# A change to a kernel

A Trainium2 kernel in raw Bass. Each change is traced through the code before it is run; then its result is given, and at the end why.

## The inputs

From the reference program:

~~~python
D_MODEL = 1024
BATCH = 1
SEQ = 512
DEPTH = 1
HEAD_DIM = 64
ATTN_HEADS = 8
ATTN_KV_HEADS = 2
ATTN_GROUP = ATTN_HEADS // ATTN_KV_HEADS
RET_HEADS = 8
ATTN_WIDTH = ATTN_HEADS * HEAD_DIM
KV_WIDTH = ATTN_KV_HEADS * HEAD_DIM
RET_WIDTH = RET_HEADS * HEAD_DIM
MIX_WIDTH = ATTN_WIDTH + RET_WIDTH
IN_PROJ = ATTN_WIDTH + 2 * KV_WIDTH + 4 * RET_WIDTH
WINDOW = 128
BLOCK = 128
RET_CHUNK = 128
ROPE_THETA = 10000.0
D_FF = -(-8 * D_MODEL // (3 * 256)) * 256
EPS = 1e-6
NEG_INF = -1e30
D_FF_2 = 2816
MLSTM_HEADS = 4
MLSTM_DQK = 128
MLSTM_DV = 256
MLSTM_CHUNK = 64
CONV_WIDTH = 4
FOX_HEADS = 16
FOX_DH = 64
FOX_BLOCK = 128
N_MOD = 9
MLSTM_QK = MLSTM_HEADS * MLSTM_DQK
MLSTM_V = MLSTM_HEADS * MLSTM_DV
FOX_W = FOX_HEADS * FOX_DH
MIX_SPLITS = (MLSTM_QK, MLSTM_QK, MLSTM_V, MLSTM_V, MLSTM_HEADS, MLSTM_HEADS, FOX_W, FOX_W, FOX_W, FOX_HEADS, D_MODEL, D_MODEL)
MIX_WIDTH_2 = 2 * MLSTM_QK + 2 * MLSTM_V + 2 * MLSTM_HEADS + 3 * FOX_W + FOX_HEADS + 2 * D_MODEL
def setup_inputs(seed=0):
    out = dict(first_inputs(seed))
    for name, value in second_inputs(seed + 1).items():
        if name != "x":
            out[name + "_2"] = value
    return out
def setup_inputs(seed=0):
    import zlib
    import numpy as np
    out = dict(_drawn_inputs(seed))
    spreads = {}
    factors = {'attn_norm_w': 2.814,
     'q_norm_w': 8.0,
     'k_norm_w': 8.0,
     'attn_sink': 8.0,
     'ret_norm_w': 6.735,
     'ffn_norm_w': 4.19,
     'b_ada_2': 4.579,
     'ffn1_norm_g_2': 8.0,
     'mix_norm_g_2': 8.0,
     'conv_b_2': 64.0,
     'mlstm_norm_g_2': 64.0,
     'fox_q_norm_g_2': 8.0,
     'fox_k_norm_g_2': 8.0,
     'ffn2_norm_g_2': 8.0,
     'conv_w_2': 8.0}
    for name, (base, spread) in spreads.items():
        noise = np.random.default_rng([zlib.crc32(name.encode()), seed]).standard_normal(out[name].shape)
        drawn = base * np.exp(spread * noise) if base else spread * noise
        out[name] = __import__('jax').numpy.asarray(drawn.astype(out[name].dtype))
    for name, factor in factors.items():
        out[name] = (out[name] * factor).astype(out[name].dtype)
    return out
~~~

## The kernel

This version passes the check below. Parts that the changes do not touch are left out, as marked.

~~~python
from contextlib import ExitStack
import numpy as np
import concourse.bass as bass
from concourse import mybir
F32 = mybir.dt.float32
F32R = mybir.dt.float32r
BF16 = mybir.dt.bfloat16
ALU = mybir.AluOpType
ACT = mybir.ActivationFunctionType
AX = mybir.AxisListType
P = 128
S = 512
D = 1024
KC = D // P
NB = S // P
DH = 64
FF = 2816
FC = FF // P
HALF = FC // 2
WC = KC * P
DC = HALF * P
EPS = 1e-6
NEG = -1e30
AH = 8
# ... lines 25 to 33 left out
N_ATT, N_RET, N_OUT, N_FF, N_DOWN = 6, 16, 8, 2 * FC, 16
N_MLSTM, N_FOX, N_MERGE = 6 * MH, 24, 32
SLAB = {}
# ... lines 37 to 41 left out
    SLAB[_name], TILE[_name] = _n, _q
# ... lines 43 to 57 left out
def build(nc, x_in, cols_in, const_in, rel_in, w_in, wd_in, ada_in, c_in, gates_in, out):
    ctx = ExitStack()
    with ctx:
        def sb(name, shape, dt=F32, scope=ctx):
            return scope.enter_context(nc.sbuf_tensor(name, shape, dt))
        sems = {}
        def sem(name):
            if name not in sems:
                sems[name] = ctx.enter_context(nc.semaphore(name))
            return sems[name]
        def primed(count):
            return count + 1
# ... lines 70 to 72 left out
        raw = sb("raw", [P, 2, DC])
        whi = sb("whi", [P, 2, DC], F32R)
        wlo = sb("wlo", [P, 2, DC], F32R)
# ... lines 76 to 79 left out
        ident = sb("ident", [P, P])
        ones = sb("ones", [P, P])
        blk = sb("blk", [P, P])
        identb = sb("identb", [P, P], BF16)
        ge = sb("ge", [P, P])
        geb = sb("geb", [P, P], BF16)
        leb = sb("leb", [P, P], BF16)
        ssum = sb("ssum", [P, S])
        sqn = sb("sqn", [P, 2, S])
        rstd = sb("rstd", [P, S])
        tmp = (sqn[:, 0, :], sqn[:, 1, :], ssum[:])
        gates_raw = sb("gates_raw", [P, KC * 96])
# ... lines 92 to 97 stand in the diff
        acth = sb("acth", [P, FC, S], F32R, ffs)
        actl = sb("actl", [P, FC, S], F32R, ffs)
        gsil = sb("gsil", [P, 2, S], F32, ffs)
        aprod = sb("aprod", [P, 2, S], F32, ffs)
        adaw = sb("adaw", [P, 2, D], F32, ffs)
        crow = sb("crow", [P, D], F32, ffs)
# ... lines 104 to 114 left out
        cos = sb("cos", [P, S], F32, abs_)
        sin = sb("sin", [P, S], F32, abs_)
        rot = sb("rot", [P, P], F32, abs_)
        leconst = sb("leconst", [P, P], F32, abs_)
        rraw = sb("rraw", [P, 2, S], F32, abs_)
        rsq = sb("rsq", [P, S], F32, abs_)
        rr = sb("rr", [P, S], F32, abs_)
        rt = sb("rt", [P, 2, S], F32, abs_)
# ... lines 123 to 129 left out
        vraw = sb("vraw", [P, S], F32, abs_)
        vtok = sb("vtok", [P, NB, P], F32, abs_)
        prob = sb("prob", [P, 2, S], F32, abs_)
        pT = sb("pT", [P, 2, S], F32, abs_)
# ... lines 134 to 196 left out
        bank = [ctx.enter_context(nc.psum_tensor(f"bank{i}", [P, S], F32)) for i in range(8)]
        proj = bank[0:2]
        def c1(name, i=0, rows=slice(0, P)):
            if isinstance(i, int):
                return col[rows, COL[name] + i:COL[name] + i + 1]
            return col[rows, bass.ds(i + COL[name], 1)]
        def chunk(t, m):
            flat = t[:].rearrange("p c s -> p (c s)") if len(t.shape) == 3 else t
            return flat[:, m * S:m * S + S] if isinstance(m, int) else flat[:, bass.ds(m * S, S)]
        BESIDE = (((0, 0, 7),), ((0, 7, 8), (1, 0, 3), 0, (1, 3, 5)), ((1, 5, 8), (2, 0, 2), 1, (2, 2, 3)), ((2, 3, 6), 2, (2, 6, 8)))
        RET_BESIDE = (((0, 0, 8),), ((1, 0, 6),), ((1, 6, 8), (2, 0, 4)), ((2, 4, 8),))
        QT = 1 + AH // 2
# ... lines 209 to 213 left out
            lo, hi = keys(k // 2)
            return (hi - lo + 1) * P
        FIRST = {1: "ff0", 2: "ff1", 3: "mlstm", 4: "ff2"}
        NORM = (1, 2, 4)
        def chunk_free(r, c):
# ... lines 219 to 224 stand in the diff
            for name in PRIMED:
                sp.sem_inc(sem(name), 1)
            def load(n, s, src, width):
                if not isinstance(n, int) or n >= 2:
                    sp.wait_ge(sem("w_lo"), primed(n - 1))
                sp.dma_start(raw[:, s, 0:width], src).then_inc(sem(f"raw_in{s}"), 16)
            def downs_before(n0):
                return sum(N_DOWN for d in ("down0", "down1", "down2") if SLAB[d] < n0)
            def load_wide(i, per, n0, k):
                n = n0 - downs_before(n0) + k
                src = w_in[n] if i is None else w_in[bass.ds(i * per + n, 1)].rearrange("a p n -> (a p) n")
                load(n0 + k if i is None else i * per + (n0 + k), (n0 + k) % 2, src, WC)
            def wide_loop(n0, pairs):
                with sp.Fori(0, pairs) as i:
                    for k in range(2):
                        load_wide(i, 2, n0, k)
            def load_down(run, i, k):
                load(i * 2 + (SLAB[f"down{run}"] + k), k % 2,
                     wd_in[bass.ds(i * 2 + (run * N_DOWN + k), 1)].rearrange("a p n -> (a p) n"), DC)
            def down_loop(run, first=0):
                with sp.Fori(0, N_DOWN // 2 - first) as i:
                    for k in range(2):
# ... lines 247 to 265 stand in the diff
                    sp.dma_start(crow[:], c_in).then_inc(sem("c_in"), 16)
                load_wide(None, 4, SLAB["ff0"], s)
            def load_ada(i, r0, s):
                sp.wait_ge(sem("ada_acc"), primed(i * 4 + (r0 + max(s - 1, 0))))
                sp.dma_start(adaw[:, s % 2, :], ada_in[bass.ds(i * 4 + (r0 + s), 1)].rearrange("a p n -> (a p) n")
                             ).then_inc(sem(f"ada_in{s % 2}"), 16)
            with sp.Fori(0, ADA0) as i:
                for s in range(4):
                    load_wide(i, 4, SLAB["ff0"] + 4, s)
                    load_ada(i, 0, s)
            wide_loop(SLAB["ff0"] + 4 * (ADA0 + 1), (N_FF - 4 * (ADA0 + 1)) // 2)
# ... lines 277 to 292 left out
            with sp.Fori(0, KC // 2) as i:
                for s in range(2):
                    sp.wait_ge(sem(f"evac{s}"), primed(i + (base + 1)))
                    sp.dma_start(out[:, bass.ds(i * (2 * S) + s * S, S)], chunk(h, i * 2 + s)).then_inc(sem("stored"), 16)
            sp.wait_ge(sem("stored"), 16 * KC)
        @block.gpsimd
        def _(pool):
            def low_loop(n0, count, width):
                with pool.Fori(0, count // 2) as i:
                    for s in range(2):
                        pool.wait_ge(sem("w_hi"), i * 2 + (n0 + s + 1))
                        nc.gpsimd.tensor_tensor(wlo[:, s, 0:width], raw[:, s, 0:width], whi[:, s, 0:width].bitcast(F32),
                                                ALU.subtract).then_inc(sem("w_lo"), 1)
            def after_norm(r):
                n = SLAB[FIRST[r]]
                if r == 3:
                    pool.wait_ge(sem("w_lo"), primed(n + 3))
                    pool.wait_ge(sem("w_hi"), n + 4)
                    nc.gpsimd.tensor_tensor(wlo[:, 1, 0:WC], raw[:, 1, 0:WC], whi[:, 1, 0:WC].bitcast(F32),
# ... lines 312 to 318 stand in the diff
            low_loop(SLAB["ff1"], 2, WC)
            after_norm(2)
            low_loop(SLAB["ff1"] + 4, N_FF - 4, WC)
            low_loop(SLAB["down1"], N_DOWN, DC)
            low_loop(SLAB["mlstm"], 2, WC)
            after_norm(3)
            low_loop(SLAB["mlstm"] + 4, SLAB["ff2"] + 2 - SLAB["mlstm"] - 4, WC)
            after_norm(4)
            low_loop(SLAB["ff2"] + 4, N_FF - 4, WC)
            low_loop(SLAB["down2"], N_DOWN, DC)
        @block.tensor
        def _(pe):
            def slab(n, s, b, uses, ih, il, chunks, first=True, last=True, ready=None, part=None):
                lo, hi = part or (0, len(chunks))
                if lo == 0:
                    pe.wait_ge(sem("w_lo"), primed(n + 1))
                if lo == 0 and first:
                    pe.wait_ge(sem(f"evac{b}"), primed(uses))
                for j in range(lo, hi):
                    k = chunks[j]
                    if ready:
                        pe.wait_ge(sem(ready[0]), primed(ready[1] + k + 1))
                    W = slice(j * P, j * P + P)
                    for a, (w, v) in enumerate(((whi, ih), (whi, il), (wlo, ih))):
                        mm = nc.tensor.matmul(proj[b][:], w[:, s, W], v[:, k, :], start=first and j == 0 and a == 0,
                                              stop=last and j == len(chunks) - 1 and a == 2, skip_group_check=True)
                if hi == len(chunks):
                    mm.then_inc(sem("mm_done"), 1)
# ... lines 347 to 358 stand in the diff
                    if j == 0:
                        pe.wait_ge(sem("z_lo"), primed(KC * r + k + 1))
                        if k == 2:
                            norm_sum(r)
                            if r > 1:
                                pe.wait_ge(sem("shifts"), r - 1)
                        if k == 4:
                            norm_sum_last(r)
                    if r > 1:
                        for a, w in enumerate((hi, lo)):
                            nc.tensor.matmul(bank[5][0:rows, at:at + 2], w(k), shs[:, r - 2, k, :], start=k == 0 and a == 0,
                                             stop=k == KC - 1 and a == 1, skip_group_check=True)
                    for a, (w, v) in enumerate(((hi, xh), (hi, xl), (lo, xh))):
                        mm = nc.tensor.matmul(dst, w(k), v[:, k, :], start=k == 0 and a == 0, stop=k == KC - 1 and a == 2,
                                              skip_group_check=True)
# ... lines 374 to 377 left out
            def unscaled_slab(r, s, dst, at, j):
                pe.wait_ge(sem("w_lo"), primed(SLAB[FIRST[r]] + s + 1))
                unscaled(r, lambda k: whi[:, s, k * P:(k + 1) * P], lambda k: wlo[:, s, k * P:(k + 1) * P], dst, at, j, "mm_done")
            def down(run):
                with pe.Fori(0, KC // 2) as i:
                    for s in range(2):
                        for f in range(2):
                            n = i * 4 + (SLAB[f"down{run}"] + 2 * s + f)
                            slab(n, f, s, i + (TILE[f"down{run}"] + s) // 2, acth, actl,
                                 range(f * HALF, f * HALF + HALF), first=f == 0, last=f == 1,
                                 ready=("act_lo", run * FC))
            def transpose_values(src, dst_bank, done):
                for b in range(NB):
                    tr = nc.tensor.transpose(dst_bank[:, b * P:(b + 1) * P], src[:, b * P:(b + 1) * P], ident[:])
# ... lines 392 to 400 stand in the diff
                W = window(2 * b)
                if b > 0:
                    pe.wait_ge(sem("probs"), t * 8 + 2 * b)
                elif t == 0:
                    pe.wait_ge(sem("rope_out"), primed(2))
# ... lines 406 to 408 left out
                for e in range(2):
                    H = slice(e * DH, e * DH + DH)
                    nc.tensor.matmul(bank[2 + e][:, 0:W], qall[H, t, b * P:(b + 1) * P], kf[H, C], start=True, stop=False, skip_group_check=True)
                for e in range(2):
                    dst = bank[2 + e]
# ... lines 414 to 417 left out
                    nc.tensor.matmul(dst[:, W:W + 1], ident[:], c1("sink", t + e * (AH // 2)), start=True, stop=True,
                                     skip_group_check=True).then_inc(sem("scores"), 1)
# ... lines 420 to 424 left out
                    pe.wait_ge(sem("rope_out"), primed(t * 2 + QT))
# ... lines 426 to 428 left out
            def win_values(t, b):
# ... lines 430 to 436 left out
                for j in range(hi - lo + 1):
                    for e in range(2):
                        H = slice(e * DH, e * DH + DH)
# ... lines 440 to 445 left out
                    pe.wait_ge(sem("rope_out"), primed(t * 2 + QT))
                else:
                    pe.wait_ge(sem("rope_part"), t * 4 + (2 * QT + 1))
                nc.tensor.matmul(bank[4][:], rot[:], rraw[:, j, :], start=True, stop=True).then_inc(sem("rope_rot"), 1)
            def ret_keys_turn(t):
                pe.wait_ge(sem("rope_out"), primed(t * 2 + (QT + 2)))
# ... lines 452 to 454 left out
            def ret_scores():
                for b in range(NB):
                    for e in range(2):
                        H, B = slice(e * DH, e * DH + DH), slice(b * P, (b + 1) * P)
# ... lines 459 to 461 left out
            def ret_states(t):
# ... lines 463 to 465 left out
                for e in range(2):
                    for b in range(NB):
                        mm = nc.tensor.matmul(kv[:, e, :, b], kz[:, b, e, :], rvtok[:, b, e * DH:e * DH + DH], start=True, stop=True,
                                              skip_group_check=True)
                mm.then_inc(sem("ret_kv"), 1)
            def ret_inner(t):
                pe.wait_ge(sem("ret_decayed"), t * 2 + 2)
                for b in range(NB):
                    for e in range(2):
                        H, B = slice(e * DH, e * DH + DH), slice(b * P, (b + 1) * P)
                        nc.tensor.matmul(bank[4][H, B], rvtok[:, b, H], prob[:, e, B], start=b == 0, stop=False, skip_group_check=True)
            def ret_cross(t):
# ... lines 478 to 480 left out
                for c in range(NB):
                    for e in range(2):
                        H, C = slice(e * DH, e * DH + DH), slice(c * P, (c + 1) * P)
                        at = 1 + e * NB * DH + c
# ... lines 485 to 491 left out
            def mixing_step(t, more=True):
                for b in range(NB):
# ... lines 494 to 506 left out
                    else:
                        for j, lo, hi in RET_BESIDE[b]:
                            wide("ret", t, 4, j, part=(lo, hi))
# ... lines 510 to 515 left out
                transpose_values(vraw, bank[4], "vT")
                wide("ret", t, 4, 3, part=(0, 5))
                ret_states(t)
                ret_inner(t)
                if more:
# ... lines 521 to 538 stand in the diff
            pe.wait_ge(sem("evac1"), primed(N_ATT // 2))
            transpose_values(vraw, bank[4], "vT")
            for t in range(AH // 2 - 1):
                mixing_step(t)
            mixing_step(AH // 2 - 1, more=False)
            for s, lo, hi in ((0, 0, 2), (0, 2, KC - 1), (1, 0, KC // 2), (0, KC - 1, KC), (1, KC // 2, KC)):
                if (s, lo) == (0, 2):
                    ret_sum(AH // 2 - 1)
                wide("out", 0, 2, s, ready=("y_lo", 0), ih=yh, il=yl, part=(lo, hi))
            with pe.Fori(0, N_OUT // 2 - 1) as i:
                for s in range(2):
                    wide("out", i, 2, s + 2, ih=yh, il=yl)
# ... lines 551 to 624 left out
            def fox_scores(t, tt, b):
# ... lines 626 to 630 left out
                for e in range(2):
                    H = slice(e * DH, e * DH + DH)
                    nc.tensor.matmul(bank[2 + e][:, 0:W], fq[H, tt, b * P:W], fk[H, tt, 0:W], start=True, stop=False,
                                     skip_group_check=True)
                for e in range(2):
                    H = slice(e * DH, e * DH + DH)
                    nc.tensor.matmul(bank[2 + e][:, 0:W], selp[H, tt, :], fsp[H, 0:W], start=False, stop=False,
                                     skip_group_check=True)
                for e in range(2):
                    nc.tensor.matmul(bank[2 + e][:, W - P:W], identb[:], leb[:], start=False, stop=True,
                                     skip_group_check=True).then_inc(sem("scores"), 1)
# ... lines 642 to 648 left out
            def fox_values(t, b):
# ... lines 650 to 653 left out
                for j in range(b + 1):
                    for e in range(2):
                        H = slice(e * DH, e * DH + DH)
# ... lines 657 to 715 left out
        def _(act):
            def split(i, per, n0, k, width):
                s = (n0 + k) % 2
                act.wait_ge(sem(f"raw_in{s}"), i * (8 * per) + ((n0 + k) // 2 * 16 + 16))
                if not isinstance(i, int) or i * per + n0 + k >= 2:
                    act.wait_ge(sem("mm_done"), i * per + (n0 + k - 1))
                nc.scalar.activation(whi[:, s, 0:width], raw[:, s, 0:width], ACT.Copy).then_inc(sem("w_hi"), 1)
# ... lines 723 to 736 left out
            def matmuls(n):
                act.wait_ge(sem("mm_done"), n)
            def square_chunk(r, m, k):
                if r > 0 or m > 1:
                    act.wait_ge(sem("ssum"), primed(m + ((KC - 1) * r - 1)))
                nc.scalar.activation(sqn[:, k, :], chunk(h, m), ACT.Square).then_inc(sem("sq"), 1)
            def inverse_root(name, i, src, dst, width):
                nc.scalar.activation(dst, src, ACT.Ln, scale=1.0 / width, bias=epsc[:]).then_inc(sem(name + "_ln"), 1)
                act.wait_ge(sem(name + "_ln"), i + 1)
                nc.scalar.activation(dst, dst, ACT.Exp, scale=-0.5).then_inc(sem(name + "_rstd"), 1)
            def z_high(r, m, weight):
                nc.scalar.activation(chunk(xh, m), chunk(h, m), ACT.Identity, scale=weight(m)).then_inc(sem("z_hi"), 1)
            def norm(r, shift=None, splits={}):
                act.wait_ge(sem("norm_sum"), primed(r + 1))
                inverse_root("norm", r, bank[6][:], rstd[:], D)
                for c in range(KC):
# ... lines 753 to 757 left out
                    if shift is None:
                        nc.scalar.activation(xh[:, c, :], tmp[c % 3], ACT.Copy).then_inc(sem("x_hi"), 1)
                        continue
                    sh = modc[:, shift * KC + c:shift * KC + c + 1]
                    nc.scalar.activation(xh[:, c, :], tmp[c % 3], ACT.Identity, bias=sh).then_inc(sem("x_hi"), 1)
            act.preload_act_table_set("natural_log_exp_and_others")
            act.wait_ge(sem("ones"), 1)
            def attn_weight(m):
                return c1("attn_norm", m)
            act.wait_ge(sem("cols_in"), 16)
            split(0, 2, 0, 0, WC)
            for c in range(KC):
# ... lines 770 to 792 stand in the diff
                if k >= 2:
                    act.wait_ge(sem("pT_ready"), t * 8 + (k - 1))
                st = stat[:, e, :]
                W = window(k) + 1
                nc.scalar.activation(prob[:, e, 0:W], bank[2 + e][:, 0:W], ACT.Exp, bias=st[:, 1:2],
                                     accum_out=st[:, 2:3]).then_inc(sem("probs"), 1)
            def win_copy(t, k):
# ... lines 800 to 802 left out
                nc.scalar.activation(pT[:, k % 2, 0:window(k)], bank[5 + k % 2][:, 0:window(k)],
                                     ACT.Copy).then_inc(sem("pT_copied"), 1)
            def ret_bands(t):
                act.wait_ge(sem("decay_log"), t * 4 + 4)
                nc.scalar.activation(band[:], band[:], ACT.Exp).then_inc(sem("decay"), 1)
            def ret_query_decays(t):
                for d in range(2):
                    at = (t * 2 + d) * P
                    nc.scalar.activation(xi[:, at:at + P], rel[:, (2 + d) * P:(3 + d) * P], ACT.Exp,
                                         scale=lgp[:, d * 4 + t:d * 4 + t + 1]).then_inc(sem("ret_consts"), 1)
            def ret_key_decays():
                for d in range(2):
                    H = slice(d * DH, d * DH + DH)
                    nc.scalar.activation(zeta[:, d * RH:(d + 1) * RH], lg[:, d * RH:(d + 1) * RH], ACT.Exp,
                                         scale=rel[:, 4 * P + d:4 * P + d + 1]).then_inc(sem("ret_consts"), 1)
# ... lines 818 to 821 left out
            def mixing_step(t, more=True, tail=True):
# ... lines 823 to 837 left out
                nc.scalar.activation(chunk(yh, t * 2), bank[7][:], ACT.Copy).then_inc(sem("y_hi"), 1)
                split(t, 4, n, 4, WC)
                act.wait_ge(sem("vT"), t + 2)
                nc.scalar.activation(rvtok[:].rearrange("p b n -> p (b n)"), bank[4][:], ACT.Copy).then_inc(sem("vtok"), 1)
                if more:
                    win_exps(t + 1, 0)
                    win_exps(t + 1, 1)
                act.preload_act_table(ACT.Silu)
                act.wait_ge(sem("evac1"), primed(t * 2 + (TILE["ret"] // 2 + 2)))
                nc.scalar.activation(rsil[:], rsil[:], ACT.Silu).then_inc(sem("ret_sil"), 1)
                split(t, 4, n, 5, WC)
                act.preload_act_table_set("natural_log_exp_and_others")
# ... lines 850 to 866 stand in the diff
            nc.scalar.activation(vtok[:].rearrange("p b n -> p (b n)"), bank[4][:], ACT.Copy).then_inc(sem("vtok"), 1)
            mixing_step(0, tail=False)
            with act.Fori(0, AH // 2 - 2) as i:
                mixing_step(i + 1)
            mixing_step(AH // 2 - 1, more=False)
            ret_roots(AH // 2 - 1)
            def square_added(r, name, i, s, weight):
                act.wait_ge(sem(f"evac{s}"), primed(i + ((TILE[name] + s) // 2 + 1)))
                square_chunk(r, i * 2 + s, s)
# ... lines 876 to 898 left out
                        act.wait_ge(sem("evac1"), primed(i * 2 + (TILE[f"ff{run}"] // 2 + 2 * i0 + jj + 1)))
# ... lines 900 to 918 left out
                act.wait_ge(sem("evac1"), primed(TILE[f"ff{run}"] // 2 + 2))
# ... lines 920 to 947 left out
            def conv_tile(hd, j, i, s):
                matmuls(i * 6 + (SLAB["mlstm"] + s + 1))
                act.wait_ge(sem("m_conv"), primed(hd * 2))
                nc.scalar.activation(qz[:, j, CONV - 1:], proj[j][:], ACT.Identity,
                                     bias=c1("b_mlstm", i * 6 + s)).then_inc(sem(f"evac{j}"), 1)
                split(i, 6, SLAB["mlstm"], s + 2, WC)
# ... lines 954 to 959 left out
            def mlstm_head(hd, more=True, first=False):
                n = SLAB["mlstm"]
                for j in range(2):
                    matmuls(hd * 6 + (n + j + 3))
                    act.wait_ge(sem("m_turned"), primed(hd * 2))
                    nc.scalar.activation(mvT[:, j, :], proj[j][:], ACT.Identity,
                                         bias=c1("b_mlstm", hd * 6 + (j + 2))).then_inc(sem(f"evac{j}"), 1)
# ... lines 967 to 980 left out
                nc.scalar.activation(so[:, 0, :], proj[0][:], ACT.Identity,
                                     bias=c1("b_mlstm", hd * 6 + 4)).then_inc(sem("evac0"), 1)
# ... lines 983 to 987 left out
                if first:
                    act.wait_ge(sem("m_cols"), 1)
                    cols = bank[6][:, 0:NB * 96].rearrange("p (b n) -> p b n", b=NB)
                    nc.scalar.activation(acol[:].rearrange("p (b n) -> p b n", b=NB), cols[:, :, 64:64 + MH],
                                         ACT.Copy).then_inc(sem("m_acols"), 1)
                    nc.scalar.activation(emmc[:].rearrange("p (n b) -> p b n", b=NB), cols[:, :, 32:32 + MH], ACT.Exp,
                                         scale=-1.0).then_inc(sem("m_acols"), 1)
                act.wait_ge(sem("m_bcast"), hd + 1)
                act.wait_ge(sem("m_nMd"), primed(hd))
                nc.scalar.activation(nM[:], bank[4][:], ACT.Copy).then_inc(sem("m_nM"), 1)
# ... lines 998 to 1002 left out
                nc.scalar.activation(so[:, 1, :], proj[1][:], ACT.Identity,
                                     bias=c1("b_mlstm", hd * 6 + 5)).then_inc(sem("evac1"), 1)
                split(hd, 6, n, 7, WC)
                mlstm_weight(hd, 2)
                mlstm_weight(hd, 3)
                act.preload_act_table(ACT.Sigmoid)
                act.wait_ge(sem("evac1"), primed(hd * 3 + (TILE["mlstm"] // 2 + 3)))
# ... lines 1010 to 1015 stand in the diff
                    spent = Dm[:, c // 2, c % 2 * DV:c % 2 * DV + DV]
                    nc.scalar.activation(spent, bank[4 + c][:, 0:DV], ACT.Square, scale=rden[:, c:c + 1],
# ... lines 1018 to 1027 stand in the diff
                    fox_tile(0, 0, 1, 1)
                for j in range(2):
                    act.wait_ge(sem("m_gated"), primed(hd * 2 + (j + 1)))
                    nc.scalar.activation(chunk(yah, hd * 2 + j), hn[:, j, :], ACT.Copy).then_inc(sem("m_yhi"), 1)
            def fox_tile(p, i, s, j, later=False):
                matmuls(i * 6 + (SLAB["fox"] + s + 1))
                act.wait_ge(sem("f_qk"), primed(p * 2))
                bias = c1("b_fox", i * 6 + s)
                nc.scalar.activation(fsq[:, j, :], proj[s % 2][:], ACT.Square, bias=bias)
                nc.scalar.activation(fraw[:, j, :], proj[s % 2][:], ACT.Identity, bias=bias).then_inc(sem(f"evac{s % 2}"), 1)
                if not later:
                    split(i, 6, SLAB["fox"], s + 2, WC)
# ... lines 1040 to 1058 left out
            def fox_values(i, s):
                matmuls(i * 6 + (SLAB["fox"] + s + 1))
                nc.scalar.activation(fvraw[:], proj[s % 2][:], ACT.Identity,
                                     bias=c1("b_fox", i * 6 + s)).then_inc(sem(f"evac{s % 2}"), 1)
# ... lines 1063 to 1067 left out
            def merge_tile(j):
                matmuls(SLAB["merge"] + j + 1)
                if j == 1:
                    nc.scalar.activation(br[:, 0, :], proj[1][:], ACT.Copy).then_inc(sem("evac1"), 1)
                else:
                    nc.scalar.activation(sg[:, j // 2, :], proj[0][:], ACT.Identity,
                                         bias=c1("b_merge", j // 2)).then_inc(sem("evac0"), 1)
# ... lines 1075 to 1119 left out
            def merge_step(i, ahead):
                n = SLAB["merge"] + 4
                for j in range(2):
                    matmuls(i * 4 + (n + 2 * j + 1))
                    act.wait_ge(sem("evac1"), primed(i * 2 + (TILE["merge"] // 2 + j + 1)))
                    nc.scalar.activation(sg[:, j, :], proj[0][:], ACT.Sigmoid,
                                         bias=c1("b_merge", i * 2 + (j + 2))).then_inc(sem("evac0"), 1)
# ... lines 1127 to 1143 left out
        def _(dve):
            V = nc.vector
            def matmuls(n):
                dve.wait_ge(sem("mm_done"), n)
            def add_square(r, m, k):
                dve.wait_ge(sem("sq"), m + (KC * r + 1))
                dve.wait_ge(sem("ssum"), primed(m + (KC - 1) * r))
                V.tensor_tensor(ssum[:], ssum[:], sqn[:, k, :], ALU.add).then_inc(sem("ssum"), 1)
# ... lines 1152 to 1158 stand in the diff
                                       ALU.subtract).then_inc(sem("z_lo"), 1)
            def norm(r, weight, shift=None, beside=None):
                def scaled(c):
                    if c >= 3:
                        dve.wait_ge(sem("x_lo"), primed(KC * (r - 1) + c - 2))
                    V.scalar_tensor_tensor(tmp[c % 3], chunk(h, c), weight(c), rstd[:], ALU.mult,
                                           ALU.mult).then_inc(sem("x_scaled"), 1)
                def low(c):
                    dve.wait_ge(sem("x_hi"), KC * (r - 1) + c + 1)
                    sh = 0.0 if shift is None else modc[:, shift * KC + c:shift * KC + c + 1]
                    V.scalar_tensor_tensor(xl[:, c, :], tmp[c % 3], sh, xh[:, c, :].bitcast(F32), ALU.add,
                                           ALU.subtract).then_inc(sem("x_lo"), 1)
                def weight_low(s):
                    n = SLAB[FIRST[r]] + 2 + s
                    dve.wait_ge(sem("w_lo"), primed(n))
                    dve.wait_ge(sem("w_hi"), n + 1)
                    V.tensor_tensor(wlo[:, s, 0:WC], raw[:, s, 0:WC], whi[:, s, 0:WC].bitcast(F32),
                                    ALU.subtract).then_inc(sem("w_lo"), 1)
                dve.wait_ge(sem("norm_rstd"), r + 1)
# ... lines 1178 to 1184 left out
                        beside()
                    if c == 5 and r == 3:
                        weight_low(0)
                    if c + 3 < KC:
                        scaled(c + 3)
# ... lines 1190 to 1220 stand in the diff
                    dve.wait_ge(sem("rope_out"), primed(p))
# ... lines 1222 to 1230 stand in the diff
                dve.wait_ge(sem("rope_rstd"), p + 1)
                V.tensor_tensor(dst, rt[:, 0, :], rr[:], ALU.mult).then_inc(sem("rope_out"), 1)
            def ret_rope(t, j, part):
                p = t * 2 + (QT + j)
                if part < 2:
                    rope_part(p, j, 4, part)
                else:
                    dve.wait_ge(sem("rope_part"), p * 2 + 2)
                    V.tensor_tensor((rqf, rkf)[j][:], rt[:, 0, :], rt[:, 1, :], ALU.add).then_inc(sem("rope_out"), 1)
            def ret_tile(t, j):
                matmuls(t * 4 + (SLAB["ret"] + j + 1))
                if j < 2:
                    V.scalar_tensor_tensor(rraw[:, j, :], proj[j][:], DH ** -0.5 if j else 1.0, rstd[:], ALU.mult,
                                           ALU.mult).then_inc(sem(f"evac{j}"), 1)
                else:
                    V.tensor_tensor((vraw, rsil)[j - 2][:], proj[j - 2][:], rstd[:], ALU.mult).then_inc(sem(f"evac{j - 2}"), 1)
            def ret_queries(t):
                dve.wait_ge(sem("rope_out"), primed(t * 2 + (QT + 1)))
                for e in range(2):
                    H = slice(e * DH, e * DH + DH)
                    for d in range(2):
                        at = xi[:, bass.ds(t * (2 * P) + d * P, P)][H].unsqueeze(1).to_broadcast([DH, NB - 1, P])
# ... lines 1253 to 1261 left out
            def ret_decayed(t, e):
                dve.wait_ge(sem("ret_scores"), t * 2 + (e + 1))
                D = band[:, e * P:(e + 1) * P].unsqueeze(1).to_broadcast([P, NB, P])
# ... lines 1265 to 1292 left out
            def ret_decay_logs(t):
# ... lines 1294 to 1297 left out
                for e in range(2):
                    at = slice(e * NB * DH, (e + 1) * NB * DH)
# ... lines 1300 to 1316 left out
            def mixing_step(t, more=True, tail=True):
# ... lines 1318 to 1345 left out
                V.tensor_tensor(chunk(yl, t * 2), bank[7][:], chunk(yh, t * 2).bitcast(F32), ALU.subtract).then_inc(sem("y_lo"), 1)
# ... lines 1347 to 1354 left out
            for e in range(2):
                H = slice(e * DH, e * DH + DH)
                V.tensor_copy(lgp[H, :].rearrange("p (d t) -> p d t", d=2), lg[H, :].rearrange("p (d t e) -> p d t e", d=2, e=2)[:, :, :, e]
                              ).then_inc(sem("lgp"), 1)
            for p in range(QT):
                if p == QT - 1:
                    win_maxima(0, 0)
# ... lines 1362 to 1368 stand in the diff
            V.memset(qx[0:DH, :, 0:P], 0.0).then_inc(sem("ret_pads"), 1)
            V.memset(qx[DH:P, :, S - P:S], 0.0).then_inc(sem("ret_pads"), 1)
            dve.wait_ge(sem("rel_in"), 16)
            dve.wait_ge(sem("ret_consts"), 12)
            mixing_step(0, tail=False)
            with dve.Fori(0, AH // 2 - 2) as i:
                mixing_step(i + 1)
            mixing_step(AH // 2 - 1, more=False)
# ... lines 1377 to 1382 left out
            def add_tile(name, per, r, gate, i, s, last=False):
                m = i * 2 + s
                matmuls(i * (2 * per) + (SLAB[name] + per * (s + 1)))
                V.scalar_tensor_tensor(chunk(h, m), proj[s][:], gate(m), chunk(h, m), ALU.mult,
                                       ALU.add).then_inc(sem(f"evac{s}"), 1)
# ... lines 1388 to 1406 left out
                V.tensor_tensor(aprod[:, jj, :], proj[1][:], gsil[:, jj, :], ALU.mult).then_inc(sem("evac1"), 1)
# ... lines 1408 to 1416 left out
                V.tensor_tensor(aprod[:, 0, :], bank[3][:], rstd[:], ALU.mult).then_inc(sem("evac1"), 1)
# ... lines 1418 to 1420 left out
                dve.wait_ge(sem("evac1"), primed(TILE[f"ff{run}"] // 2 + 1))
# ... lines 1422 to 1445 left out
            def modulations(r0, r1, v0, v1):
                at = slice(3 * r0 * KC, 3 * r1 * KC)
# ... lines 1448 to 1659 left out
                V.tensor_tensor(br[:, j, :], proj[1][:], sg[:, j, :], ALU.mult).then_inc(sem("evac1"), 1)
            def merged(m):
                dve.wait_ge(sem("evac1"), primed(m * 2 + (TILE["merge"] // 2 + 2)))
# ... lines 1663 to 1666 left out
            dve.wait_ge(sem("evac1"), primed(TILE["merge"] // 2 + 1))
# ... lines 1668 to 1680 left out
def constants():
    p = np.arange(P)
    ident = np.eye(P, dtype=np.float32)
    blk = (p[:, None] // DH == p[None, :] // DH).astype(np.float32)
    rot = np.zeros((P, P), np.float32)
# ... lines 1686 to 1690 left out
    ge = np.where(p[None, :] >= p[:, None], 0.0, NEG).astype(np.float32)
# ... lines 1692 to 1723 left out
    att = [tile(w_in, c) for c in (slice(kv0, kv0 + P), *pair, slice(kv0 + P, kv0 + 2 * P))]
# ... lines 1725 to 1747 left out
    for at, c in gate_rows:
# ... lines 1749 to 1778 left out
~~~

## The check

Each version is built for the chip and then run in the instruction-level simulator with its race detector on. The run must end, and the outputs must be finite and agree with the reference within bounds. A version can fail by a data race, a semaphore race, a deadlock, NaN or inf, wrong values, a read of memory that it has not written, or a refusal by the build. The simulator fills memory that was never written with NaN and refuses most reads of bytes that still belong to an earlier tile.

## Change 1, to the kernel above

~~~diff
--- before.py
+++ after.py
@@ -92,6 +92,7 @@
         stat = sb("stat", [P, 2, 8])
         lg = sb("lg", [P, 2 * RH])
         epsc = sb("epsc", [P, 1])
+        eps2 = sb("eps2", [P, 1])
         shs = sb("shs", [P, 3, KC, 2], F32R)
         fb = sb("fb", [P, 4])
         ffs = ExitStack()
@@ -219,6 +220,7 @@
             if c < KC - 1:
                 return "z_used", (r - 1) * (KC - 1) + c + 1
             return ("gates", 1) if r == 3 else ("mm_done", SLAB[FIRST[r]] + 2)
+        first_squares = (sqn[:, 0, :], rt[:, 0, :], rt[:, 1, :], prob[:, 0, :], prob[:, 1, :], pT[:, 0, :], pT[:, 1, :], sqn[:, 1, :])
         block = ctx.enter_context(nc.Block())
         @block.sync
         def _(sp):
@@ -247,19 +249,25 @@
                         load_down(run, i, 2 * first + k)
             def load_x(c):
                 sp.dma_start(h[:, c * 2 * S:(c + 1) * 2 * S], x_in[:, c * 2 * S:(c + 1) * 2 * S]).then_inc(sem(f"x_in{c}"), 16)
+            def load_const(dst, at, n, name):
+                sp.dma_start(dst[:], const_in[:, at:at + n]).then_inc(sem(name), 16)
             sp.dma_start(col[:], cols_in).then_inc(sem("cols_in"), 16)
             load_wide(None, 2, 0, 0)
-            load_x(0)
-            load_x(1)
+            for c in range(KC // 2):
+                load_x(c)
             load_wide(None, 2, 0, 1)
-            load_x(2)
-            load_x(3)
-            for dst, at, n in ((blk, P, P), (rot, 2 * P, P), (sin, 5 * P + S, S), (cos, 5 * P, S), (ident, 0, P), (ge, 3 * P, P),
-                               (leconst, 4 * P, P)):
-                sp.dma_start(dst[:], const_in[:, at:at + n]).then_inc(sem("const_in"), 16)
+            load_wide(None, 2, 2, 0)
+            load_const(blk, P, P, "turns_in")
+            load_const(rot, 2 * P, P, "turns_in")
+            load_const(sin, 5 * P + S, S, "angles_in")
+            load_const(cos, 5 * P, S, "angles_in")
+            load_const(ident, 0, P, "const_in")
+            load_const(ge, 3 * P, P, "const_in")
+            load_const(leconst, 4 * P, P, "const_in")
             sp.dma_start(rel[:], rel_in).then_inc(sem("rel_in"), 16)
+            load_wide(None, 2, 2, 1)
             sp.dma_start(gates_raw[:], gates_in).then_inc(sem("gates_in"), 16)
-            wide_loop(2, (SLAB["ff0"] - 2) // 2)
+            wide_loop(4, (SLAB["ff0"] - 4) // 2)
             for s in range(4):
                 if s == 2:
                     sp.wait_ge(sem("mm_done"), SLAB["ff0"])
@@ -312,7 +320,10 @@
                                             ALU.subtract).then_inc(sem("w_lo"), 1)
                 else:
                     pool.wait_ge(sem("w_lo"), primed(n + 4))
-            low_loop(0, SLAB["ff0"] + 2, WC)
+            pool.wait_ge(sem("w_hi"), 1)
+            nc.gpsimd.tensor_tensor(wlo[:, 0, 0:WC], raw[:, 0, 0:WC], whi[:, 0, 0:WC].bitcast(F32), ALU.subtract).then_inc(sem("w_lo"), 1)
+            pool.wait_ge(sem("w_lo"), primed(2))
+            low_loop(2, SLAB["ff0"], WC)
             after_norm(1)
             low_loop(SLAB["ff0"] + 4, N_FF - 4, WC)
             low_loop(SLAB["down0"], N_DOWN, DC)
@@ -347,12 +358,12 @@
             def wide(name, i, per, s, ready=None, ih=xh, il=xl, part=None):
                 slab(i * per + (SLAB[name] + s), s % 2, s % 2, i * (per // 2) + (TILE[name] + s) // 2, ih, il,
                      range(KC), ready=ready, part=part)
-            def norm_sum(r):
+            def norm_sum(r, at=6):
                 pe.wait_ge(sem("ssum"), primed((KC - 1) * (r + 1)))
-                nc.tensor.matmul(bank[6][:], ones[:], ssum[:], start=True, stop=False, skip_group_check=True)
-            def norm_sum_last(r):
+                nc.tensor.matmul(bank[at][:], ones[:], ssum[:], start=True, stop=False, skip_group_check=True)
+            def norm_sum_last(r, at=6):
                 pe.wait_ge(sem("sq"), KC * (r + 1))
-                nc.tensor.matmul(bank[6][:], ones[:], sqn[:, (KC - 1) % 2, :], start=False, stop=True,
+                nc.tensor.matmul(bank[at][:], ones[:], sqn[:, (KC - 1) % 2, :], start=False, stop=True,
                                  skip_group_check=True).then_inc(sem("norm_sum"), 1)
             def unscaled(r, hi, lo, dst, at, j, done, rows=P):
                 for k in range(KC):
@@ -392,9 +403,11 @@
                 tr.then_inc(sem(done), 1)
             pe.wait_ge(sem("ones"), 1)
             def sums_and_turn(p):
-                pe.wait_ge(sem("rope_raw"), p + 1)
-                pe.wait_ge(sem("rope_out"), primed(p))
-                nc.tensor.matmul(bank[5][:], blk[:], rsq[:], start=True, stop=True).then_inc(sem("rope_ss"), 1)
+                pe.wait_ge(sem(f"evac{p % 2}"), primed(p // 2 + 1))
+                pe.wait_ge(sem("rope_out"), primed(max(p - 1, 0)))
+                nc.tensor.matmul(bank[5 + p % 2 * 2][:], blk[:], rsq[:], start=True, stop=True).then_inc(sem("rope_ss"), 1)
+                if p > 0:
+                    pe.wait_ge(sem("rope_part"), p * 2 - 1)
                 nc.tensor.matmul(bank[6][:], rot[:], rraw[:, p % 2, :], start=True, stop=True).then_inc(sem("rope_rot"), 1)
             def win_scores(t, b):
                 lo, hi = keys(b)
@@ -521,18 +534,24 @@
                     win_scores(t + 1, 0)
                 wide("ret", t, 4, 3, part=(5, KC))
                 ret_cross(t)
+            for _ in range(20):
+                nc.tensor.matmul(bank[7][:, 0:P], ones[:], ones[:], start=True, stop=True)
             for p in range(N_ATT):
                 if p == 0:
-                    wide("att", 0, 2, 0, ready=("z_lo", 0), part=(0, KC - 1))
-                    norm_sum(0)
-                    norm_sum_last(0)
-                    wide("att", 0, 2, 0, ready=("z_lo", 0), part=(KC - 1, KC))
+                    wide("att", 0, 2, 0, ready=("z_lo", 0))
                     continue
-                wide("att", 0, 2, p, part=(0, KC // 2))
+                if p == 2:
+                    wide("att", 0, 2, p, part=(0, 2))
+                    norm_sum(0, at=4)
+                    norm_sum_last(0, at=4)
+                    wide("att", 0, 2, p, part=(2, KC // 2))
+                else:
+                    wide("att", 0, 2, p, part=(0, KC // 2))
                 if p == 1:
-                    pe.wait_ge(sem("const_ready"), 1)
+                    pe.wait_ge(sem("turns_in"), 32)
                 sums_and_turn(p - 1)
                 if p == N_ATT - 1:
+                    pe.wait_ge(sem("const_ready"), 1)
                     win_scores(0, 0)
                 wide("att", 0, 2, p, part=(KC // 2, KC))
             wide("ret", 0, 4, 0, part=(0, 4))
@@ -770,23 +789,25 @@
                 if c % 2 == 0:
                     act.wait_ge(sem(f"x_in{c // 2}"), 16)
                 z_high(0, c, attn_weight)
-                square_chunk(0, c, c % 2)
-                if c == 3:
-                    split(0, 2, 0, 1, WC)
-            act.wait_ge(sem("norm_sum"), primed(1))
-            inverse_root("norm", 0, bank[6][:], rstd[:], D)
+            split(0, 2, 0, 1, WC)
+            def first_square(c):
+                nc.scalar.activation(first_squares[c], chunk(h, c), ACT.Square).then_inc(sem("sq"), 1)
+            def first_norm():
+                act.wait_ge(sem("norm_sum"), primed(1))
+                nc.scalar.activation(ssum[:], bank[4][:], ACT.Copy).then_inc(sem("sumx"), 1)
+                inverse_root("norm", 0, bank[4][:], rstd[:], D)
             def rope_tile(p):
-                act.wait_ge(sem(f"evac{p % 2}"), primed(p // 2 + 1))
+                matmuls(p + 1)
                 act.wait_ge(sem("rope_out"), primed(max(p - 1, 0)))
-                nc.scalar.activation(rsq[:], pT[:, p % 2, :], ACT.Square)
-                nc.scalar.activation(rraw[:, p % 2, :], pT[:, p % 2, :], ACT.Identity,
-                                     scale=c1("q_norm" if p else "k_norm")).then_inc(sem("rope_raw"), 1)
+                nc.scalar.activation(rsq[:], proj[p % 2][:], ACT.Square)
+                nc.scalar.activation(rraw[:, p % 2, :], proj[p % 2][:], ACT.Identity,
+                                     scale=c1("q_norm" if p else "k_norm")).then_inc(sem(f"evac{p % 2}"), 1)
                 split(0, 2, 0, p + 2, WC)
             def rope_roots(p):
-                act.wait_ge(sem("rope_ss"), p + 1)
-                if p > 0:
-                    act.wait_ge(sem("rope_out"), primed(p))
-                inverse_root("rope", p, bank[5][:], rr[:], DH)
+                act.wait_ge(sem("rope_var"), p + 1)
+                nc.scalar.activation(rr[:], rr[:], ACT.Ln, scale=1.0 / DH, bias=eps2[:]).then_inc(sem("rope_ln"), 1)
+                act.wait_ge(sem("rope_ln"), p + 1)
+                nc.scalar.activation(rr[:], rr[:], ACT.Exp, scale=-0.5).then_inc(sem("rope_rstd"), 1)
             def win_exps(t, k):
                 e = k % 2
                 act.wait_ge(sem("negmax"), t * 8 + (k + 1))
@@ -850,17 +871,24 @@
                 act.wait_ge(sem("ret_values"), t + 1)
                 nc.scalar.activation(rsq[:], bank[4][:], ACT.Square).then_inc(sem("ret_sq"), 1)
             act.wait_ge(sem("q_scale"), 1)
-            for p in range(QT):
-                rope_tile(p)
+            first_square(0)
+            rope_tile(0)
+            for c in range(1, KC):
+                first_square(c)
+            rope_tile(1)
+            first_norm()
+            rope_roots(0)
+            for p in range(1, QT):
+                if p > 1:
+                    rope_tile(p)
                 if p == QT - 1:
                     win_exps(0, 0)
                 rope_roots(p)
-                if p == 0:
+                if p == 1:
                     act.wait_ge(sem("rel_in"), 16)
                     act.wait_ge(sem("lgp"), 2)
                     ret_key_decays()
-                else:
-                    ret_query_decays(p - 1)
+                ret_query_decays(p - 1)
             split(0, 2, 0, N_ATT + 1, WC)
             win_exps(0, 1)
             act.wait_ge(sem("vT"), 1)
@@ -1010,6 +1038,10 @@
                 for j in range(2):
                     nc.scalar.activation(so[:, j, :], so[:, j, :], ACT.Sigmoid).then_inc(sem("m_sig"), 1)
                 act.preload_act_table_set("natural_log_exp_and_others")
+                if more:
+                    conv_tile(hd + 1, 0, hd, 6)
+                else:
+                    fox_tile(0, 0, 0, 0)
                 act.wait_ge(sem("m_values"), primed(hd * NB + NB))
                 act.wait_ge(sem("m_rden"), hd + 1)
                 for c in range(NB):
@@ -1018,10 +1050,6 @@
                                          accum_out=hss[:, c:c + 1]).then_inc(sem("m_sq"), 1)
                 act.wait_ge(sem("m_sq"), hd * NB + NB)
                 inverse_root("m", hd, hss[:], hrs[:], DV)
-                if more:
-                    conv_tile(hd + 1, 0, hd, 6)
-                else:
-                    fox_tile(0, 0, 0, 0)
                 if more:
                     conv_tile(hd + 1, 1, hd, 7)
                 else:
@@ -1152,7 +1180,7 @@
             def clear_sum(r):
                 dve.wait_ge(sem("norm_sum"), primed(r))
                 V.memset(ssum[:], 0.0).then_inc(sem("ssum_clear"), 1)
-                dve.wait_ge(sem("ssum_clear"), r + 1)
+                dve.wait_ge(sem("ssum_clear"), r)
             def z_low(r, m, weight):
                 dve.wait_ge(sem("z_hi"), m + (KC * r + 1))
                 V.scalar_tensor_tensor(chunk(xl, m), chunk(h, m), weight(m), chunk(xh, m).bitcast(F32), ALU.mult,
@@ -1190,31 +1218,35 @@
                 if r != 3:
                     weight_low(1)
             V.memset(epsc[:], EPS)
+            V.memset(eps2[:], EPS * EPS)
             V.memset(ones[:], 1.0).then_inc(sem("ones"), 1)
-            clear_sum(0)
             dve.wait_ge(sem("cols_in"), 16)
             for c in range(KC):
                 z_low(0, c, lambda m: c1("attn_norm", m))
-                if c < KC - 1:
-                    add_square(0, c, c % 2)
+            dve.wait_ge(sem("w_lo"), primed(1))
+            dve.wait_ge(sem("w_hi"), 2)
+            V.tensor_tensor(wlo[:, 1, 0:WC], raw[:, 1, 0:WC], whi[:, 1, 0:WC].bitcast(F32), ALU.subtract).then_inc(sem("w_lo"), 1)
+            dve.wait_ge(sem("sq"), 2)
+            V.tensor_tensor(ssum[:], first_squares[0], first_squares[1], ALU.add).then_inc(sem("ssum"), 2)
+            for c in range(2, KC - 1):
+                dve.wait_ge(sem("sq"), c + 1)
+                dve.wait_ge(sem("ssum"), primed(c))
+                V.tensor_tensor(ssum[:], ssum[:], first_squares[c], ALU.add).then_inc(sem("ssum"), 1)
             V.tensor_scalar(lg[:], col[:, COL["decay_f"]:COL["decay_f"] + 2 * RH], -1.0, None, ALU.mult).then_inc(sem("lg"), 1)
             dve.wait_ge(sem("lg"), 1)
             V.tensor_tensor(lg[:], lg[:], col[:, COL["decay_f"]:COL["decay_f"] + 2 * RH], ALU.min).then_inc(sem("lg"), 1)
             V.tensor_scalar(c1("q_norm"), c1("q_norm"), DH ** -0.5, None, ALU.mult).then_inc(sem("q_scale"), 1)
             V.tensor_scalar(col[:, COL["fox_q"]:COL["fox_q"] + FH // 2], col[:, COL["fox_q"]:COL["fox_q"] + FH // 2], DH ** -0.5, None,
                             ALU.mult).then_inc(sem("q_scale"), 1)
-            def att_scaled(p):
-                matmuls(p + 1)
-                if p == 0:
-                    dve.wait_ge(sem("norm_rstd"), 1)
-                if p > 1:
-                    dve.wait_ge(sem("rope_raw"), p - 1)
-                V.tensor_tensor(pT[:, p % 2, :] if p < QT else vraw[:], proj[p % 2][:], rstd[:], ALU.mult).then_inc(sem(f"evac{p % 2}"), 1)
-            att_scaled(0)
-            dve.wait_ge(sem("const_in"), 16 * 7)
-            V.tensor_copy(identb[:], ident[:])
-            V.tensor_copy(geb[:], ge[:])
-            V.tensor_copy(leb[:], leconst[:]).then_inc(sem("const_ready"), 1)
+            def local_values():
+                matmuls(N_ATT)
+                dve.wait_ge(sem("norm_rstd"), 1)
+                V.tensor_tensor(vraw[:], proj[1][:], rstd[:], ALU.mult).then_inc(sem("evac1"), 1)
+            def const_casts():
+                dve.wait_ge(sem("const_in"), 16 * 3)
+                V.tensor_copy(identb[:], ident[:])
+                V.tensor_copy(geb[:], ge[:])
+                V.tensor_copy(leb[:], leconst[:]).then_inc(sem("const_ready"), 1)
             def rope_part(p, slot, turned, part):
                 if part == 0:
                     dve.wait_ge(sem("rope_rot"), p + 1)
@@ -1222,9 +1254,17 @@
                     V.tensor_tensor(rt[:, 0, :], bank[turned][:], sin[:], ALU.mult).then_inc(sem("rope_part"), 1)
                 else:
                     V.tensor_tensor(rt[:, 1, :], rraw[:, slot, :], cos[:], ALU.mult).then_inc(sem("rope_part"), 1)
+            def rope_var(p):
+                dve.wait_ge(sem("rope_ss"), p + 1)
+                dve.wait_ge(sem("sumx"), 1)
+                V.scalar_tensor_tensor(rr[:], ssum[:], DH * EPS / D, bank[5 + p % 2 * 2][:], ALU.mult,
+                                       ALU.add).then_inc(sem("rope_var"), 1)
             def normed_rope(p, dst):
+                if p == 0:
+                    dve.wait_ge(sem("angles_in"), 32)
                 for part in range(2):
                     rope_part(p, p % 2, 6, part)
+                rope_var(p)
                 dve.wait_ge(sem("rope_part"), p * 2 + 2)
                 V.tensor_tensor(rt[:, 0, :], rt[:, 0, :], rt[:, 1, :], ALU.add).then_inc(sem("rope_sum"), 1)
                 dve.wait_ge(sem("rope_sum"), p + 1)
@@ -1362,7 +1402,10 @@
                     win_maxima(0, 1)
                     win_scale(0, 0)
                 normed_rope(p, qall[:, p - 1, :] if p else kf[:])
-                att_scaled(p + 1)
+                if p == 0:
+                    const_casts()
+                if p == QT - 1:
+                    local_values()
                 if p == QT - 1:
                     win_scale(0, 1)
             V.memset(rst[:], 0.0).then_inc(sem("ret_pads"), 1)
~~~

### Trace

1. The diff in order.
 - `eps2`: a new [P, 1] SBUF tensor.
 - `first_squares`: eight [P, S] views over `sqn`, `rt`, `prob` and `pT`.
 - Sync queue: x chunks come earlier, slabs 2 and 3 are loaded by hand, and constants count on `turns_in`, `angles_in` and `const_in`; `wide_loop` starts at 4.
 - Pool: slab 0 low part, a wait on `w_lo`, then `low_loop(2, SLAB["ff0"], WC)`.
 - PE: `norm_sum`/`norm_sum_last` take a bank (4 for r = 0). `sums_and_turn` alternates banks 5 and 7. Twenty matmuls go into bank 7, and the norm sum moves into p = 2.
 - ACT: squares move out of the `z_high` loop into `first_square`. `first_norm` is added, `rope_tile` reads PSUM, and `rope_roots` waits on `rope_var`.
 - ACT in the mLSTM head: `conv_tile`/`fox_tile` is issued earlier.
 - DVE: `clear_sum` count lowered by one, and `clear_sum(0)` gone. Slab 1's low part and the `ssum` adds over `first_squares` come in, along with `local_values`, `const_casts` and `rope_var`.

2. `eps2` and the formula. `V.memset(eps2[:], EPS * EPS)` precedes the `ones` memset, and its increment is waited for by `act.wait_ge(sem("ones"), 1)`. The old value was y·r / sqrt(mean(y²)·r² + eps) with 1/r² = S/D + eps. Dividing by r gives sqrt(mean(y²) + eps·S/D + eps²). The new code forms `ssum * DH*EPS/D + sum(y²)`, scales by 1/DH and adds eps². This is the same value, so the algebra closes.

3. Loads. `load(2, …)` waits `w_lo` ≥ primed(1) = 2, met by the prime plus Pool's slab 0 subtract. That subtract waits `w_hi` ≥ 1, from `split(0, 2, 0, 0, WC)`, which needs `raw_in0` ≥ 16. Slab 3 waits `w_lo` ≥ 3, which DVE's slab 1 subtract supplies. That subtract waits `w_lo` ≥ 2 and `w_hi` ≥ 2. ACT's second split, after the eight `z_high`, gives `w_hi` = 2 with no wait on `mm_done`, because n = 1. No cycle arises here.

4. Pool count. The old loop covered SLAB["ff0"] + 2 slabs from 0. The new one covers SLAB["ff0"] slabs from 2, so the end is the same. `pool.wait_ge(sem("w_lo"), primed(2))` orders Pool's slab 2 after DVE's slab 1. The count closes.

5. `ssum` count. The first add increments by 2, so with the prime the value is 3. c = 2 waits primed(2) = 3. c = 6 waits primed(6) = 7 and leaves 8. `norm_sum(0)` waits primed(7) = 8. The Trainium skill gives compute increments as 1 and does not say that a 2 is refused, so this is a small open point. `clear_sum(1)` now waits `ssum_clear` ≥ 1, matching the removed clear.

6. Does each `first_square` get issued before DVE needs it? The ACT queue after `ones` is: `cols_in`, split 0, eight `z_high`, split 1 (the new defs issue nothing), then the context line `act.wait_ge(sem("q_scale"), 1)`, and only then `first_square(0)`. In the `z_high` loop the line `square_chunk(0, c, c % 2)` is removed, so no printed instruction before that wait increments `sq`.

7. Who increments `q_scale`? On DVE, `V.tensor_scalar(c1("q_norm"), c1("q_norm"), DH ** -0.5, …).then_inc(sem("q_scale"), 1)`. The DVE order before it is: memsets, eight `z_low`, slab 1 subtract, `dve.wait_ge(sem("sq"), 2)`, first add, then for c = 2..6 `dve.wait_ge(sem("sq"), c + 1)` (3 up to 7), the two `lg` ops, and then `q_scale`.

8. Values by hand. After the eight `z_low`, `sq` is 0 and DVE stops at `sq` ≥ 2. ACT finishes split 1 and stops at `q_scale` ≥ 1 with `q_scale` = 0. Raising `sq` needs `first_square(0)` and `first_square(1)`, both behind ACT's wait. Raising `q_scale` needs DVE to pass `sq` ≥ 2 and then 3, 4, 5, 6 and 7. Each wait stands on its own in-order stream, so neither is passed.

9. Could priming break the cycle? The `PRIMED` list is left out. Waits on primed names go through `primed(...)`. `q_scale` is waited for as plain 1, and `sq` as plain `m + (KC * r + 1)` or `KC * (r + 1)`. A primed `q_scale` would make ACT's wait empty, so the printed convention says that it is not primed. Could a left-out ACT line issue the squares? `first_square` is new with this diff, so no unchanged line can call it. In the earlier version ACT's squares all came before this wait, so the same context line was harmless there.

10. A second cycle sits behind the first. Were the wait passed, `rope_tile(0)` comes after `first_square(0)` and before `first_square(1)`. It waits only on `mm_done` ≥ 1 and the primed `rope_out`. PE's slab 0 needs `z_low` and `w_lo` ≥ 2, neither of which depends on `sq`. The only tie is `q_scale`.

11. The remaining places, briefly. The first seven views in `first_squares` are read by DVE before DVE writes `rt`. `prob` is rewritten by `win_exps` only after `negmax`, later on DVE. The copy of bank 4 into `ssum` follows `norm_sum`, so PE has read the old `ssum`. DVE reads it behind `sumx`. In `sums_and_turn`, bank 6 is rewritten for p > 0 after `rope_part` ≥ 2p − 1, which is the sin product of tile p − 1. `const_casts` waits 48, for three loads. Nothing found here comes ahead of the block.

12. Would the build or a race come earlier? The twenty matmuls on bank 7 follow `ones` and nothing else uses the bank then. `ones` as both operands is legal SBUF fp32. The `z_high`/`z_low` pairs are ordered by `z_hi`. Nothing printed stops the run before both engines reach their waits.

13. Weighing. The cycle in steps 6 to 8 occurs on every schedule: ACT waits `q_scale` before the first square, and DVE waits for squares before `q_scale`. PE then starves, because `norm_sum(0)` never gets `ssum` and `rope_tile(0)` never frees the projection bank. The increment of 2 is a lesser doubt. The forecast is a deadlock.

Verdict before the run: it deadlocks (chance of passing: 3 in 100).

### Result

The version deadlocked.

~~~text
DeadlockException: Deadlock detected!
simulate(): machine quiescent with 7 timeline(s) still parked — deadlock:
  Core 0: ACT waits for DVE, DVE waits for ACT.
  The program has branches, so an instruction said to be still to come may never run.
  Core 0: ACT is stuck at I-5176 (Activation, kernel.py:794): q_scale (Sem190) is 0 and must be >= 1. DVE I-7399 (TensorScalarPtr, kernel.py:1238) would add 1, but comes 14 instructions after I-7379, where DVE is stuck; 1 more instruction would add to it.
  Core 0: DVE is stuck at I-7379 (EventSemaphore, just before kernel.py:1230): sq (Sem146) is 0 and must be >= 2. ACT I-5176 (Activation, kernel.py:794) would add 1, but ACT is stuck at it; 23 more instructions would add to it.
  Core 0: PL is stuck at I-503 (TensorTensor, kernel.py:312): w_hi (Sem142) is 2 and must be >= 3. ACT I-5183 (Activation, kernel.py:741) would add 1, but comes 5 instructions after I-5176, where ACT is stuck; 125 more instructions would add to it.
  Core 0: PE is stuck at I-730 (EventSemaphore, just before kernel.py:408): evac0 (Sem102) is 1 and must be >= 2. ACT I-5180 (Activation, kernel.py:803) would add 1, but comes 3 instructions after I-5176, where ACT is stuck; 57 more instructions would add to it.
  Core 0: SP is stuck at I-9782 (FusedRegOps, just before kernel.py:232): w_lo (Sem120) is 3 and must be >= 4. PL I-503 (TensorTensor, kernel.py:312) would add 1, but PL is stuck at it; 27 more instructions would add to it.
~~~

## Trying a fix

Steps 6 to 8 found it. ACT I-5176 is `first_square(0)`, held by `q_scale` 0 below 1; DVE I-7379 waits for `sq` 2, fourteen instructions before I-7399. Only `rope_tile(1)` first reads the scaled `q_norm`, so the wait belongs after the squares.

~~~diff
--- before.py
+++ after.py
@@ -871,9 +871,9 @@
                 act.wait_ge(sem("ret_values"), t + 1)
                 nc.scalar.activation(rsq[:], bank[4][:], ACT.Square).then_inc(sem("ret_sq"), 1)
-            act.wait_ge(sem("q_scale"), 1)
             first_square(0)
             rope_tile(0)
             for c in range(1, KC):
                 first_square(c)
+            act.wait_ge(sem("q_scale"), 1)
             rope_tile(1)
             first_norm()
~~~

All eight squares now precede the `q_scale` wait, so DVE can pass `sq` 2 to 7 and then scale `q_norm`. `rope_tile(0)` reads `k_norm` and needs only `mm_done` 1. No count changes. The remaining risk is a second fault behind the block, chiefly the earlier `conv_tile` and `fox_tile` in the mLSTM head, whose PE order is left out, or a left-out wait on a removed semaphore. The printed rope and norm counts close, so a pass is more likely than not. Chance of passing: 80 in 100.

The patched version passed the check.

The check found no second fault behind the block; the patched version was not run on a chip. The patch cures the cycle and takes back nothing of the change. `rope_tile(1)` still waits until DVE has done its adds. The forecast's "needs only `mm_done` 1" is false: `rope_tile(0)` also waits for the primed `rope_out` and, in its `split`, for `raw_in0` ≥ 32, which are met.

## Why change 1 failed

The deciding rule comes from the code: each queue holds the other's increment behind its own wait. The Trainium skill's page on debugging hangs lists unsatisfiable semaphore waits as a cause, and its PSUM page gives ScalarE and VectorE strict FIFO queues. Before the change `square_chunk(0, c, c % 2)` ran in the `z_high` loop, ahead of ACT's wait, and protected the same DVE order. A chip would hang too (not run).

The trace in hindsight. The forecast was right, and by the real cause, which steps 6 to 8 decided. Step 10 is false in "A second cycle sits behind the first": it finds none itself, and the patched version, which keeps `rope_tile(0)` between the first two squares, has none. Its "It waits only on `mm_done` ≥ 1 and the primed `rope_out`" also leaves out the `split` inside `rope_tile(0)`, whose wait is met by the load of slab 2 without `sq`. Step 13 is false in "PE then starves, because `norm_sum(0)` never gets `ssum`". PE stops earlier, in `sums_and_turn(0)` at p = 1, on `evac0`, whereas `norm_sum(0, at=4)` comes at p = 2. Step 9 argued around the left-out `PRIMED` list; the message's value for `q_scale` settles it. Step 5's doubt on the increment of 2 is settled for the build and the simulator, since the patched version keeps that line.

To carry over. When a producer is moved past an existing wait on its own queue, check that the instruction meeting that wait does not stand behind a wait for that same producer, whether on its own queue or through a chain of other queues.
